# A change to a kernel

A Trainium2 kernel in raw Bass. Each change is traced through the code before it is run; then its result is given, and at the end why.

## The inputs

From the reference program:

~~~python
D_MODEL = 1024
BATCH = 1
SEQ = 512
DEPTH = 1
DEC_BATCH = 1
DEC_SEQ = 32
PAST_LEN = 256
CHUNK = 64
N_META = 16
ROPE_THETA = 500000.0
EPS = 1e-6
QBLOCK = 128
A_HEADS = 8
A_NOPE = 64
A_ROPE = 32
A_V = 64
A_QRANK = 256
A_KVRANK = 128
A_SCALE = (A_NOPE + A_ROPE) ** -0.5
B_HEADS = 8
B_HEAD_DIM = 64
B_ROT = B_HEAD_DIM // 4
B_SCALE = B_HEAD_DIM ** -0.5
IDX_HEADS = 8
IDX_DIM = 64
IDX_ROT = IDX_DIM // 4
IDX_TOPK = 256
IDX_W_SCALE = (IDX_HEADS * IDX_DIM) ** -0.5
PEER_HEADS = 8
PEER_DKEY = 128
N_KEYS = 128
N_EXPERTS = N_KEYS * N_KEYS
PEER_TOPK = 16
PEER_BLOCK = 256
IN_SPLITS = (A_QRANK, A_KVRANK, A_ROPE, B_HEADS * B_HEAD_DIM, B_HEAD_DIM, B_HEAD_DIM,
             IDX_HEADS * IDX_DIM, IDX_HEADS, IDX_DIM, D_MODEL, D_MODEL)
IN_COLS = A_QRANK + A_KVRANK + A_ROPE + B_HEADS * B_HEAD_DIM + 2 * B_HEAD_DIM + IDX_HEADS * IDX_DIM + IDX_HEADS + IDX_DIM + 2 * D_MODEL
kernel_name = 'hybrid_mla_dsa_peer_stream_step'
~~~

The reference program's inputs, by name, type and shape:

~~~text
x_prompt: float32 [1, 512, 1024]
x_sample: float32 [1, 32, 1024]
cache_a_latent: float32 [1, 1, 256, 128]
cache_a_kpe: float32 [1, 1, 256, 32]
cache_b_k: float32 [1, 1, 256, 64]
cache_b_v: float32 [1, 1, 256, 64]
cache_b_idx_k: float32 [1, 1, 256, 64]
meta_tokens: float32 [16, 1024]
ln1_g: float32 [1, 1024]
w_in: float32 [1, 1024, 3688]
a_q_norm_g: float32 [1, 256]
a_kv_norm_g: float32 [1, 128]
a_w_uq: float32 [1, 256, 768]
a_w_ukv: float32 [1, 128, 1024]
a_qk_g: float32 [1, 2, 96]
b_qk_g: float32 [1, 2, 64]
w_o_a: float32 [1, 512, 1024]
w_o_b: float32 [1, 512, 1024]
w_out: float32 [1, 1024, 1024]
ln2_g: float32 [1, 1024]
peer_wq: float32 [1, 1024, 1024]
peer_subkeys: float32 [1, 8, 2, 128, 64]
peer_u: float32 [1, 16384, 1024]
peer_v: float32 [1, 16384, 1024]
~~~

## The kernel

This version passes the check below. Parts that the changes do not touch are left out, as marked.

~~~python
import numpy as np
import concourse.bass as bass
from concourse import mybir
F32 = mybir.dt.float32
F32R = mybir.dt.float32r
BF16 = mybir.dt.bfloat16
U32 = mybir.dt.uint32
ALU = mybir.AluOpType
ACT = mybir.ActivationFunctionType
AX_X = mybir.AxisListType.X
P = 128
D = 1024
DC = D // P
SEQ, DEC, META, PAST = 512, 32, 16, 256
# ... lines 15 to 24 left out
H = 8
NOPE, ROPE, AV = 64, 32, 64
AQK = NOPE + ROPE
QRANK, KVRANK = 256, 128
HD = 64
# ... lines 30 to 41 left out
COLS = C_IW + H
PJ = COLS // 4
assert PJ * 4 == COLS and PJ <= 512
NKEY = 128
PH = 8
TOPE = 16
# ... lines 48 to 93 left out
def project(nc, io, m, sem):
    pl = Plan(nc, m.free)
# ... lines 96 to 106 left out
    pl = Plan(nc, m.ring + 2 * 4 * H * DEC)
# ... lines 108 to 119 left out
    ident = m.ident
# ... lines 121 to 128 left out
    with psum("ps_x", [P, DC, P]) as ps_x, psum("ps_pj", [P, 2, 512]) as ps_pj, \
# ... lines 130 to 135 left out
        s_step = sem("a_step")
# ... lines 137 to 155 left out
        s_qk = sem("a_qk")
# ... lines 157 to 169 left out
        before = {6: 5, 4: 6, 0: 4}
# ... lines 171 to 173 left out
        def _(sp):
            sp.dma_start(x2[0][0:DEC, :], io.x_sample[:, :]).then_inc(s_x[0], 16)
            sp.dma_start(x2[0][DEC:DEC + META, :], io.meta_tokens[:, :]).then_inc(s_x[0], 16)
            sp.dma_start(latc[:, :], io.lat_t[:, :]).then_inc(s_early, 16)
            sp.dma_start(w_ukv[:, :], io.w_ukv[:, :]).then_inc(s_early, 16)
            sp.dma_start(ln1[:, :], io.ln1[:, :]).then_inc(s_early, 16)
            sp.dma_start(gains[:, :], io.gains[:, :]).then_inc(s_early, 16)
            sp.dma_start(kpec[:, :, :], io.cache_kpe[:, :].rearrange("(a p) r -> p a r", p=P)).then_inc(s_early, 16)
            for c in range(4):
                sp.dma_start(w_tok[:, c, :, :], io.w_tok[c, :, :, :]).then_inc(s_win[c], 16)
            sp.dma_start(tabs[:, :, :], io.tabs[:, :, :]).then_inc(s_small, 16)
            sp.dma_start(qg[:, :], io.q_gain[:, :]).then_inc(s_small, 16)
            sp.dma_start(w_uq[:, :, :], io.w_uq[:, :, :]).then_inc(s_small, 16)
            sp.dma_start(x2[1][:, :], io.x_prompt[0:P, :]).then_inc(s_x[1], 16)
            for n, t in enumerate(FIRST):
                sp.wait_ge(s_norm, n + 1)
                buf = pr[n]
                for dst, c0, w in OUT_COLS:
# ... lines 192 to 194 left out
                    else:
                        sp.dma_start(io.new_s[dst][:, :], buf[0:DEC, c0:c0 + w]).then_inc(s_out[n], 16)
                        sp.dma_start(io.new_p[dst][0:META, :],
                                     buf[DEC:DEC + META, c0:c0 + w]).then_inc(s_out[n], 16)
            sp.wait_ge(s_out[0], 16 * 5 * 2)
            sp.wait_ge(s_out[1], 16 * 5)
        @block.gpsimd
        def _(pool):
            nc.gpsimd.memset(ident[:, :], 0.0).then_inc(s_ident, 1)
# ... lines 204 to 207 left out
        def _(act):
            act.dma_start(m.bik_at(KCACHE, PAST)[0:HD], io.bk_t[:, :]).then_inc(s_cache, 16)
            act.dma_start(m.bik_at(KCACHE, PAST)[HD:P], io.ik_t[:, :]).then_inc(s_cache, 16)
            for a in range(2):
                act.dma_start(m.vb_of(5 + a), io.cache_bv[P * a:P * (a + 1), :]).then_inc(s_cache, 16)
# ... lines 213 to 221 left out
            def tr_out(key):
                t, kind, g = key
# ... lines 224 to 250 left out
            def mm_out(t, kind):
                r = rows_of(t) if t < NT else P
                for j in range(2):
                    act.wait_ge(s_mm, mm_index[(t, kind, j)] + 1)
# ... lines 255 to 260 left out
                    else:
# ... lines 262 to 265 left out
                        nc.scalar.copy(m.va_of(t)[0:r, 4 * j:4 * j + 4, :], kv[:, :, NOPE:]).then_inc(s_mmc, 1)
# ... lines 267 to 303 left out
        def _(dve):
# ... lines 305 to 310 left out
            def x_scale(t):
                r, n = rows_of(t), nth[t]
                dve.wait_ge(s_x[n], 16 if t < 4 else 32)
                if n:
                    dve.wait_ge(s_xT, DC * n)
                step(v.tensor_tensor_reduce(out=xs[0:r, :], in0=x2[n][0:r, :], in1=x2[n][0:r, :],
                                            scale=1.0, scalar=0.0, op0=ALU.mult, op1=ALU.add,
                                            accum_out=stx[0:r, 0:1]), s_step)
                v.tensor_scalar(stx[:, 1:2], stx[:, 0:1], 1.0 / D, EPS, ALU.mult, ALU.add).then_inc(s_ms_x, 1)
                dve.wait_ge(s_rt_x, n + 1)
                step(v.reciprocal(stx[:, 3:4], stx[:, 2:3]), s_step)
                step(v.tensor_scalar(xs[0:r, :], x2[n][0:r, :], stx[0:r, 3:4], None, ALU.mult), s_xs)
# ... lines 323 to 387 left out
            def qk_norm(t):
# ... lines 389 to 419 left out
                if new:
                    tab = tabs[0:r, t, :]
                    rotate(q[:, :, NOPE:], tab[:, 0:ROPE], tab[:, ROPE:2 * ROPE], H, ROPE // 2).then_inc(s_qk, 1)
# ... lines 423 to 437 left out
        def _(pe):
            def x_transposes(t):
# ... lines 440 to 443 left out
                for c in range(DC):
                    nc.tensor.transpose(ps_x[:, c, 0:r], xs[0:r, P * c:P * (c + 1)],
                                        ident[0:r, 0:r]).then_inc(s_xT, 1)
# ... lines 447 to 458 left out
            def turn(key):
                t, kind, g = key
# ... lines 461 to 471 left out
                else:
                    pe.wait_ge(s_qk, turn_of[t] + 1)
# ... lines 474 to 519 left out
GROUP = 32
# ... lines 521 to 528 left out
KEEP = 32
# ... lines 530 to 532 left out
WRING = 4
UNITS = 3 * H
U = 2
PASSES = [(0, 1), (2,), (3,), (4,)]
NP = len(PASSES)
CHUNKS = 3 * DC + DC + 1 + PH + 2
# ... lines 539 to 546 left out
def first_block(i):
    return BLOCKS.index((i, 0))
# ... lines 549 to 564 left out
def ticks_at(b):
    p = b // SLOTS + 1
    if p >= NP:
# ... lines 568 to 571 left out
def places(nc, m):
    pl = Plan(nc, m.mid)
    m.buf_q = pl("bufq", [P, H, P])
    m.buf_b = pl("bufb", [P, H, P])
    m.free = pl.at
# ... lines 577 to 583 stand in the diff
    m.rel = pl("rel", [P, 2, KPROMPT])
    m.logit = pl("logit", [P, 2, KPROMPT])
    m.prob = pl("prob", [P, 2, KPROMPT])
    m.prob_t = pl("probT", [P, 2, 4, P])
    m.early = pl("early", [P, H, META])
    m.early_t = pl("earlyT", [P, P])
    m.best = pl("best", [P, 8])
    m.mx = pl("mx", [P, 2, 2])
    m.total = pl("total", [P, 2, H])
# ... lines 593 to 600 stand in the diff
    m.inv_n = pl("invn", [P, NSUMS])
    m.wch = [pl(f"wch{i}", [P, D]) for i in range(WRING)]
    m.sc = pl("sc", [P, GROUPS, PH2, 2, NKEY])
# ... lines 604 to 636 left out
    m.wide_mt = first("widemt", [P, DC, P + DEC])
    m.wide_sg = first("widesg", [P, 2, DC, P + DEC])
    assert first.at <= m.late
    first = Plan(nc, m.late)
    m.qh0 = first("qh0", [P, PH, DEC])
    m.sc0 = first("sc0", [P, 1, PH2, 2, NKEY])
    m.wide_h = first("wideh", [P, DC, P + DEC + META])
    m.key0 = first("key0", [P, 2, D])
    assert first.at <= m.cached, (first.at, m.cached)
def stream(nc, io, m, sem):
    vm, bias_a, bias_b, buf_q, buf_b, buf_h = m.vm, m.bias_a, m.bias_b, m.buf_q, m.buf_b, m.buf_h
    oab, qh, score = m.oab, m.qh, m.score
    rel, logit, prob = ([x[:, a, :] for a in range(2)] for x in (m.rel, m.logit, m.prob))
    prob_t = [m.prob_t[:, a, :, :] for a in range(2)]
    ln1, qg, px, pst, inv_n = m.ln1, m.qg, m.px, m.pst, m.inv_n
# ... lines 652 to 657 stand in the diff
    sq = m.rel[:, :, :].rearrange("p a k -> p (a k)")
    spin = m.logit[:, :, :].rearrange("p a k -> p (a k)")
    cq = m.prob[:, 0, 0:2 * P].rearrange("p (a k) -> p a k", a=2)
# ... lines 661 to 663 left out
    early, early_t, best, mx, total, inv, sg, part = m.early, m.early_t, m.best, m.mx, m.total, m.inv, m.sg, m.part
    xb, hrows, st, wch, sc, work, cand, top, val = m.xb, m.hrows, m.st, m.wch, m.sc, m.work, m.cand, m.top, m.val
# ... lines 666 to 669 left out
    qh0, sc0, wide_h, key0 = m.qh0, m.sc0, m.wide_h, m.key0
    hot = cand[:, :, :].rearrange("p h (i j) -> p (h i) j", i=TOPE)
    ident = m.ident
# ... lines 673 to 698 left out
    def keys(i):
        return META + P * (tile(i) + 1) if tile(i) < 4 else PAST + DEC
    def chunks(i):
        if tile(i) < 4:
            return [(META + P * j, P, j) for j in range(tile(i) + 1)]
        return [(0, P, 5), (P, P, 6), (PAST, DEC, 4)]
    def value(kind, h, r, j):
        return m.va_of(j)[0:r, h, :] if kind == "mla" else m.vb_of(j)[0:r, :]
# ... lines 707 to 711 left out
    def scored(i, u):
        q, nk = queries(i), keys(i)
# ... lines 714 to 719 stand in the diff
        q, nk = queries(i), keys(i)
        x = buf[0:q, 0:nk]
# ... lines 722 to 724 left out
    def heads_at(i):
        if i:
            return ps_f[:, 0:2, :].rearrange("p x (c k) -> p x c k", c=4)
        return ps_f[:, 2, 0:2 * 4 * DEC].rearrange("p (x c k) -> p x c k", x=2, c=4)
    def rows_at(i, c):
        return ps_f[:, c // 4, P * (c % 4):P * (c % 4) + P] if i else ps_f[:, 2, DEC * c:DEC * (c + 1)]
# ... lines 731 to 738 left out
    G_AT, Z_AT, O_AT, LN_AT, Q_AT = 0, 2 * DC, 3 * DC, 4 * DC, 4 * DC + 1
    ASKED = [PH2 * a + b for b in range(PH2) for a in range(GROUPS)]
# ... lines 741 to 748 stand in the diff
    def loads_of(p, j):
        return place[(p, j)] // WRING + 1
    def uses_of(p, j):
        n = place[(p, j)]
        return sum((j < K_AT and j != LN_AT) or j >= J_AT for _, j in loads[n % WRING:n + 1:WRING])
    def gate_at(p, k):
        n = 6 * len(PASSES[p])
        j, r = divmod(k, n)
        return (j, 0 if r == n // 3 else 1) if 0 <= j < DC and r in (n // 3, 2 * n // 3) else None
    def tanh_at(p, k):
        n = 6 * len(PASSES[p])
        j, r = divmod(k, n)
        return j if 0 <= j < DC and r == 2 * n // 3 + 1 else None
    psum = lambda name, shape: nc.psum_tensor(name, shape, F32)
    with psum("ps_h", [P, D]) as ps_h, psum("ps_v", [P, QD]) as ps_v, \
            psum("ps_f", [P, 5, 512]) as ps_f, nc.Block() as block:
# ... lines 765 to 770 stand in the diff
        s_xsn = sem("s_xsn")
        s_xt = sem("s_xt")
        s_ht = sem("s_ht")
# ... lines 774 to 785 left out
        s_pairc = sem("s_pairc")
        s_qk = sem("s_qk")
        s_qkt = sem("s_qkt")
        s_qkc = sem("s_qkc")
        s_new = sem("s_new")
        s_vm = sem("s_vm")
        s_x = [sem(f"s_x{a}") for a in range(2)]
        s_wl = [sem(f"s_wl{i}") for i in range(WRING)]
        s_wu = [sem(f"s_wu{i}") for i in range(WRING)]
        s_step = sem("s_step")
# ... lines 796 to 809 left out
        s_ot = sem("s_ot")
        s_otc = sem("s_otc")
        s_sig = sem("s_sig")
# ... lines 813 to 822 left out
        s_sc = sem("s_sc")
# ... lines 824 to 829 left out
        s_h = sem("s_h")
        s_xc = sem("s_xc")
# ... lines 832 to 841 left out
        def _(sp):
            def load(p, j, src, n=D):
                if place[(p, j)] >= WRING:
                    p0, j0 = loads[place[(p, j)] - WRING]
                    if j0 == LN_AT:
                        sp.wait_ge(s_xs, PASSES[p0][-1] + 1)
                    elif K_AT <= j0 < J_AT:
                        sp.wait_ge(s_key, blocks_through(p0) + 1)
                    else:
                        sp.wait_ge(s_wu[slot_of(p0, j0)], uses_of(p0, j0))
                sp.dma_start(wch[slot_of(p, j)][:, 0:n], src).then_inc(s_wl[slot_of(p, j)], 16)
            def load_gate(p, n):
                j, a = divmod(n, 2)
                load(p, G_AT + n, io.w_gate[DC * a + j, :, :, :].rearrange("p c k -> p (c k)"))
            def load_x(i):
                t = tile(i)
                if i >= 2:
                    sp.wait_ge(s_xc, first_block(i - 1))
                if t < 4:
                    sp.dma_start(xb[i % 2][:, :], io.x_prompt[P * t:P * (t + 1), :]).then_inc(s_x[i % 2], 16)
                else:
                    sp.dma_start(xb[i % 2][0:DEC, :], io.x_sample[:, :]).then_inc(s_x[i % 2], 16)
            for p, members in enumerate(PASSES):
                if p:
                    i, = members
                    t = tile(i)
                    sp.wait_ge(s_key, blocks_through(p - 1) + 1)
                    sp.dma_start(xin, io.x_prompt[P * t:P * (t + 1), :]).then_inc(s_xin, 16)
                    sp.wait_ge(s_av, 2 * H * i)
                    sp.dma_start(gains, io.gains[:, :]).then_inc(s_gt, 16)
# ... lines 872 to 895 stand in the diff
                for n in range(PH):
                    load(p, Q_AT + n, io.peer_wq[ASKED[n], :, :, :].rearrange("p c k -> p (c k)"))
                if p:
                    for r in range(2):
                        load(p, K_AT + r, io.keyb[r, :, :])
            for a in range(2):
                sp.wait_ge(s_out[a], 16 * GROUPS * ((NB + 1 - a) // 2))
            sp.wait_ge(s_new, 16 * 5 * (NP - 1))
        @block.gpsimd
        def _(pool):
# ... lines 906 to 911 stand in the diff
                    pool.wait_ge(s_pick, k // TOPE + 1)
                elif k == 0:
# ... lines 914 to 919 left out
                at = bass.IndirectOffsetOnAxis(ap=index[:, n % 2, k:k + 1].bitcast(U32), axis=0)
                pool.indirect_dma_start(rows[c % RING][:, :, :].rearrange("p a d -> p (a d)"), None,
# ... lines 922 to 937 stand in the diff
                    cols, deep = (512, 2) if c < 3 else (COLS - 3 * 512, DC)
                    w = use(p, J_AT + j)[:, 0:cols * deep].rearrange("p (c k) -> p c k", c=deep)
                    for b in range(deep):
                        k = 2 * (j % 4) + b
                        ins = nc.tensor.matmul(ps_f[:, 2 + c % 2, 0:cols], buf_h[:, k, :], w[:, b, :],
                                               start=(k == 0), stop=(k == DC - 1))
                    ins.then_inc(s_wu[slot_of(p, J_AT + j)], 1)
            def turn_latents(i):
                pe.wait_ge(s_latn, i - 1)
                for j, src in enumerate((pr[:, 0:P], pr[:, P:2 * P], pr[:, C_KV:C_KPE])):
                    ins = nc.tensor.transpose(ps_f[:, 4, P * j:P * (j + 1)], src, ident[:, :])
                ins.then_inc(s_lt, 1)
            def up(p, i):
                pe.wait_ge(s_ltc, i - 1)
                pe.wait_ge(s_prq, 4 * (i - 1))
                w = [use(p, U_AT + k) for k in range(2)]
                for j in range(2):
                    for k in range(2):
                        ins = nc.tensor.matmul(ps_f[:, 2 + j, 0:4 * AQK], cq[:, k, :], w[k][:, 4 * AQK * j:4 * AQK * (j + 1)],
# ... lines 957 to 962 stand in the diff
                ins.then_inc(s_wu[slot_of(p, V_AT)], 1)
            def turn_pairs(i):
                pe.wait_ge(s_norm, i - 1)
                pe.wait_ge(s_upc, 4 * (i - 1))
                for g in range(3):
                    for j, n in enumerate(range(4 * g, 4 * g + 4) if g < 2 else [H]):
                        ins = nc.tensor.transpose(ps_f[:, g, P * j:P * (j + 1)],
                                                  pr[:, C_B + 2 * HD * n:C_B + 2 * HD * (n + 1)], ident[:, :])
                    ins.then_inc(s_pair, 1)
            def turn_heads(i):
                pe.wait_ge(s_qk, i - 1)
                for bank, src, g in ((3, qf, 0), (4, qf, 1), (0, kf, 0), (1, kf, 1)):
                    if bank < 2:
                        pe.wait_ge(s_pairc, 3 * (i - 2) + bank + 1)
# ... lines 977 to 979 left out
            def scores(i, u):
                kind, h = unit(u)
                q, nk = queries(i), keys(i)
                if u == 0 and i >= 2:
                    pe.wait_ge(s_pairc, 3 * (i - 1))
# ... lines 985 to 1019 left out
            def turn_early(i, u):
# ... lines 1021 to 1023 left out
                nc.tensor.transpose(turned()[:, 0, :], early[:, :, :].rearrange("p h k -> p (h k)"),
                                    ident[:, :]).then_inc(s_pmt, 1)
            def values_early(i, u):
                e = earlies(i, u)
                pe.wait_ge(s_pmc, e + 1)
                nc.tensor.matmul(ps_f[:, 4, :], early_t[:, :], vm[:, e % 2, :], start=False, stop=True).then_inc(s_ave, 1)
            def values(i, u):
                kind, h = unit(u)
# ... lines 1032 to 1034 left out
                if h == 0:
# ... lines 1036 to 1038 left out
                    if i == 1 and kind == "mla":
                        pe.wait_ge(s_vm, 16 * 2 * H)
# ... lines 1041 to 1048 left out
            def turn_out(i):
                q = queries(i)
                pe.wait_ge(s_o, 2 * i + 2)
                for x in range(2):
                    for c in range(4):
                        ins = nc.tensor.transpose(heads_at(i)[:, x, c, 0:q], heads_of(i)[0:q, x, P * c:P * (c + 1)],
                                                  ident[0:q, 0:q])
                    ins.then_inc(s_ot, 1)
            def use(p, j):
                pe.wait_ge(s_wl[slot_of(p, j)], 16 * loads_of(p, j))
                return wch[slot_of(p, j)]
            def gate(p, j, a):
                n = width_of(p)
                if a == 0:
                    if DC * p + j:
                        pe.wait_ge(s_sig, DC * p + j)
                w = use(p, G_AT + 2 * j + a)[:, :].rearrange("p (c k) -> p c k", c=DC)
                for k in range(DC):
# ... lines 1067 to 1077 stand in the diff
                w = use(p, Z_AT + j)[:, :].rearrange("p (x c k) -> p x c k", x=2, c=4)
                for x in range(2):
                    for k in range(4):
                        ins = nc.tensor.matmul(blended(p, j)[:, x, :], w[:, x, k, :], ot_of(p)[:, x, k, 0:n],
                                               start=(k == 0), stop=(k == 3))
                ins.then_inc(s_wu[slot_of(p, Z_AT + j)], 1)
            def out(p, k):
                pe.wait_ge(s_mt, DC * (p + 1))
                w = use(p, O_AT + k)
# ... lines 1087 to 1095 left out
                ins.then_inc(s_wu[slot_of(p, O_AT + k)], 1)
# ... lines 1097 to 1104 left out
            def ask(p, n):
# ... lines 1106 to 1114 left out
                ins.then_inc(s_wu[slot_of(p, Q_AT + n)], 1)
            def key_scores(p, i, g, heads=range(PH2)):
                pe.wait_ge(s_qc, PH * p + GROUPS * (heads[-1] + 1))
                if heads[0]:
                    pe.wait_ge(s_sc, 1)
                if p:
                    w = [use(p, K_AT + r)[:, :].rearrange("p (h k) -> p h k", h=4) for r in range(2)]
                else:
                    pe.wait_ge(s_key0, 32)
# ... lines 1124 to 1131 left out
            def front(p):
                at, members = Ticks(p), PASSES[p]
                def due(k, lag, low=0):
                    w = (k - lag) // U
                    u = w % UNITS
                    return (members[w // UNITS], u) if k >= lag and (k - lag) % U == 0 and w < at.units and u >= low else None
                for k in range(-at.base, at.all):
                    x, i = k + START, members[0]
# ... lines 1140 to 1145 stand in the diff
                            turn_latents(i)
                        if x == 16:
                            up(p, i)
# ... lines 1149 to 1156 left out
                    if (x := due(k, 6, H)) and x[0] and x[1] % H == H - 1:
                        values_early(*x)
                    if x := due(k, 0):
# ... lines 1160 to 1167 stand in the diff
                    if at.mix <= k < at.mix + DC:
                        blend(p, k - at.mix)
# ... lines 1170 to 1172 left out
                    if k == at.rows:
                        for i in members:
# ... lines 1175 to 1179 left out
                    if k == at.key or k == at.key + 1:
                        for i in members:
# ... lines 1182 to 1185 left out
            def spread(n):
                i, g = BLOCKS[n]
                here = slice(GROUP * g, GROUP * (g + 1))
# ... lines 1189 to 1196 left out
                ins.then_inc(s_h, 1)
            def residual(n):
# ... lines 1199 to 1206 left out
                ins.then_inc(s_xc, 1)
# ... lines 1208 to 1217 left out
            for b in range(NCOL + LAG):
                if b % SLOTS == 0 and b // SLOTS + 1 < NP:
# ... lines 1220 to 1224 left out
                if b < NCOL:
                    for _ in range(ticks_at(b)):
                        next(ahead)
                    n = b // SG
                    if b % SG == SG - 1 and n + 1 < NB:
# ... lines 1230 to 1237 stand in the diff
                    act.wait_ge(s_mt, DC * p)
                last_w = J_AT + min(4 * c + 3, 12)
                act.wait_ge(s_wu[slot_of(p, last_w)], uses_of(p, last_w))
# ... lines 1241 to 1245 left out
            def latents_out(i):
                act.wait_ge(s_lt, i - 1)
                for j in range(2):
# ... lines 1249 to 1255 stand in the diff
                                   ps_f[:, 2 + j, 0:4 * AQK].rearrange("p (h c) -> p h c", h=4)).then_inc(s_upc, 1)
                for j in range(2):
                    kv = ps_f[:, j, :].rearrange("p (h c) -> p h c", h=4)
                    nc.scalar.copy(kf[:, 4 * j:4 * j + 4, 0:NOPE], kv[:, :, 0:NOPE])
                    nc.scalar.copy(m.va_of(tile(i))[:, 4 * j:4 * j + 4, :], kv[:, :, NOPE:]).then_inc(s_upc, 1)
# ... lines 1261 to 1263 left out
            def pairs_out(p, i):
                last_w = O_AT + DC - 1
                act.wait_ge(s_wu[slot_of(p - 1, last_w)], uses_of(p - 1, last_w))
                for g in range(3):
                    act.wait_ge(s_pair, 3 * (i - 2) + g + 1)
                    if g < 2:
                        nc.scalar.copy(buf_b[:, 4 * g:4 * g + 4, :],
                                       ps_f[:, g, :].rearrange("p (j k) -> p j k", j=4)).then_inc(s_pairc, 1)
                    else:
                        nc.scalar.copy(m.bik_at(META + P * tile(i), P), ps_f[:, 2, 0:P]).then_inc(s_pairc, 1)
            def heads_made(p, i):
                last_w = Z_AT + DC - 1
                act.wait_ge(s_wu[slot_of(p - 1, last_w)], uses_of(p - 1, last_w))
# ... lines 1277 to 1288 left out
            def exponential(i, u):
                kind, h = unit(u)
# ... lines 1291 to 1298 left out
                nc.scalar.activation(prob[a % 2][0:q, 0:nk], logit[a % 2][0:q, 0:nk], ACT.Exp,
                                     bias=mx[0:q, a % 2, 1:2], scale=A_SCALE if x == 0 else B_SCALE,
                                     accum_out=total[0:q, x, h:h + 1]).then_inc(s_prob, 1)
            def turned_out(i, u):
# ... lines 1303 to 1308 left out
                if i:
# ... lines 1310 to 1313 left out
                    nc.scalar.copy(early[:, u % H, :], prob[a % 2][:, 0:META]).then_inc(s_pm, 1)
# ... lines 1315 to 1325 left out
            def heads_out(p, i):
                q = queries(i)
                for x in range(2):
                    act.wait_ge(s_ot, 2 * i + (x + 1 if i else 2))
                    nc.scalar.copy(ot_of(p)[:, x, :, at_of(i)], heads_at(i)[:, x, :, 0:q]).then_inc(s_otc, 1)
# ... lines 1331 to 1339 stand in the diff
            def columns(p, i):
                q = queries(i)
                for j in range(2):
# ... lines 1343 to 1345 left out
                    else:
                        src = ps_f[:, 2, 4 * DEC * j:4 * DEC * (j + 1)].rearrange("p (c k) -> p c k", c=4)
                    nc.scalar.copy(h_of(p)[:, 4 * j:4 * j + 4, at_of(i)], src).then_inc(s_h2, 1)
            def asked(p, n):
                act.wait_ge(s_wu[slot_of(p, Q_AT + n)], uses_of(p, Q_AT + n))
# ... lines 1351 to 1353 left out
            def scores_out(i, g):
# ... lines 1355 to 1358 left out
                nc.scalar.copy(sc_of(i)[:, g, :, :, :].rearrange("p h a k -> p (h a k)"), ps_f[:, key_bank(i, g), :]
                               ).then_inc(s_sc, 1)
            def first_scores_out(h):
                act.wait_ge(s_key, h + 1)
                nc.scalar.copy(sc0[:, 0, h, :, :].rearrange("p a k -> p (a k)"),
                               ps_f[:, key_bank(0, 0), 2 * NKEY * h:2 * NKEY * (h + 1)]).then_inc(s_sc, 1)
            def front(p):
                at, members = Ticks(p), PASSES[p]
                def due(k, lag, low=0, high=UNITS):
                    w = (k - lag) // U
                    u = w % UNITS
                    here = k >= lag and (k - lag) % U == 0 and w < at.units and low <= u < high
                    return (members[w // UNITS], u) if here else None
                for k in range(-at.base, at.all):
                    x, i = k + START, members[0]
# ... lines 1374 to 1379 stand in the diff
                            root_latents(i)
                        if x == 14:
# ... lines 1382 to 1393 left out
                        turned_out(*x)
                    if x := due(k, 2, H):
# ... lines 1396 to 1403 stand in the diff
                    if k == at.res:
                        for i in members:
                            root(i)
                    if k == at.rows + 1:
                        for i in members:
# ... lines 1409 to 1415 left out
                    if k == at.key + 1 or k == at.key + 2:
                        for i in members:
# ... lines 1418 to 1427 left out
            def diagonals(c):
                s = c % KEEP
                act.wait_ge(s_arg, c // 2 + 1)
                nc.scalar.activation(tan[:, s:s + 2], arg[:, s:s + 2], ACT.Tanh, scale=TANH).then_inc(s_tan, 1)
                act.wait_ge(s_tan, c // 2 + 1)
                for j in range(2):
                    nc.scalar.activation(weight[:, s + j:s + j + 1], tan[:, s + j:s + j + 1], ACT.Identity,
                                         scale=lead[:, s + j:s + j + 1], bias=lead[:, s + j:s + j + 1]).then_inc(s_w, 1)
                for j in range(2):
# ... lines 1437 to 1439 left out
                    nc.scalar.activation(diag[:, (c + j) % DRING, :], sel[:, :], ACT.Copy,
                                         scale=weight[:, s + j:s + j + 1]).then_inc(s_diag, 1)
            def block_out(n):
# ... lines 1443 to 1447 left out
                act.wait_ge(s_yo, n + 1)
                t = tile(i)
# ... lines 1450 to 1462 stand in the diff
                first_softmax(h)
            for b in range(NCOL + LAG):
                if b % SLOTS == 0 and b // SLOTS + 1 < NP:
# ... lines 1466 to 1475 left out
                    block_out(b // SG - 1)
        @block.vector
# ... lines 1478 to 1500 stand in the diff
                for n, (lo, hi) in enumerate(((0, C_KV), (C_KV, C_KPE))):
                    step(v.tensor_tensor_reduce(out=sq[:, lo:hi], in0=pr[:, lo:hi], in1=pr[:, lo:hi], scale=1.0, scalar=0.0,
                                                op0=ALU.mult, op1=ALU.add, accum_out=pst[:, 0, n:n + 1]), s_step)
# ... lines 1504 to 1512 left out
            def pair_sums(i):
                dve.wait_ge(s_prq, 4 * (i - 1))
                v.tensor_tensor_reduce(out=sq[:, C_KPE:C_B], in0=pr[:, C_KPE:C_B], in1=pr[:, C_KPE:C_B], scale=1.0, scalar=0.0,
# ... lines 1516 to 1593 left out
            def logits(i, u):
                kind, h = unit(u)
# ... lines 1596 to 1604 left out
                step(v.tensor_tensor_reduce(out=shaped(i, logit[a % 2]), in0=scored(i, u), in1=bias, scale=1.0, scalar=NEG,
                                            op0=ALU.add, op1=ALU.max, accum_out=mx[0:q, a % 2, 0:1]), s_logit)
                v.tensor_scalar(mx[0:q, a % 2, 1:2], mx[0:q, a % 2, 0:1],
                                -(A_SCALE if kind == "mla" else B_SCALE), None, ALU.mult).then_inc(s_max, 1)
            def normalise(i, u):
                kind, _ = unit(u)
                q, x = queries(i), 0 if kind == "mla" else 1
# ... lines 1612 to 1616 left out
                if i >= 2:
                    dve.wait_ge(s_ot, 2 * i)
                step(v.tensor_tensor(heads_of(i)[0:q, x, :].rearrange("p (h c) -> p h c", h=H),
                                     ps_f[0:q, 4, :].rearrange("p (h c) -> p h c", h=H),
# ... lines 1621 to 1627 stand in the diff
                step(v.tensor_tensor(mt_of(p)[:, j, 0:n], part[:, 0, 0:n], part[:, 1, 0:n], ALU.add), s_mt)
            def residual(p, i):
                q = queries(i)
                x, sums = xb[i % 2], st[:, i % 2, :]
                dve.wait_ge(s_x[i % 2], 16 * (i // 2 + 1))
                if i >= 2:
                    dve.wait_ge(s_h, first_block(i - 1))
                last_w = O_AT + DC - 1
                dve.wait_ge(s_wu[slot_of(p, last_w)], uses_of(p, last_w))
# ... lines 1637 to 1646 left out
                v.tensor_scalar(sums[:, 1:2], sums[:, 0:1], 1.0 / D, EPS, ALU.mult, ALU.add).then_inc(s_ms, 1)
# ... lines 1648 to 1655 left out
            def front(p):
                at, members = Ticks(p), PASSES[p]
                def due(k, lag, low=0, high=UNITS):
                    w = (k - lag) // U
                    u = w % UNITS
                    here = k >= lag and (k - lag) % U == 0 and w < at.units and low <= u < high
                    return (members[w // UNITS], u) if here else None
                for k in range(-at.base, at.all):
                    x, i = k + START, members[0]
                    if k < 0:
                        if x == 2:
                            x_sum(i)
                        if x == 4:
# ... lines 1669 to 1674 stand in the diff
                            latent_norm(i)
                        if x == 16:
                            pair_sums(i)
# ... lines 1678 to 1719 left out
            def choose(n, part_no):
                i, g = BLOCKS[n]
                if part_no < 4:
                    h, a = part_no // 2, part_no % 2
                    if part_no == 0:
                        dve.wait_ge(s_sc, n + 2)
# ... lines 1726 to 1760 left out
            def first_choose(h):
                here = slice(TOPE * h, TOPE * (h + 1))
                dve.wait_ge(s_sc, h + 1)
# ... lines 1764 to 1789 left out
            def dot(c):
                n, k = c // SG, c % SG
                if k == 0:
                    dve.wait_ge(s_h, n + 1)
                dve.wait_ge(s_uv[c % RING], 16 * (c // RING + 1))
                u = rows[c % RING][:, 0, :]
                v.tensor_tensor_reduce(out=u, in0=u, in1=ps_h[:, :], scale=1.0, scalar=0.0, op0=ALU.mult, op1=ALU.add,
                                       accum_out=dots[:, c % KEEP:c % KEEP + 1]).then_inc(s_dot, 1)
# ... lines 1798 to 1832 left out
def hybrid_step(nc, io):
    m = Names()
    m.end = 229344
    pl = Plan(nc, BASE)
    m.ident = pl("ident", [P, P])
# ... lines 1838 to 1846 left out
    pl = Plan(nc, m.cached)
# ... lines 1848 to 1862 left out
    def va_of(t):
        return va[:, t, :, :] if t < 4 else va_c[:, t - 4, :, :]
    def vb_of(t):
# ... lines 1866 to 1871 stand in the diff
def rotary_tables():
    pos = np.concatenate([META + np.arange(SEQ), PAST + np.arange(DEC), np.arange(META)]).astype(np.float32)
# ... lines 1874 to 1883 left out
def lay_out(x):
# ... lines 1885 to 1897 left out
    w_o = np.stack([rows(a["w_o_a"][0]), rows(a["w_o_b"][0])])
    subkeys = a["peer_subkeys"][0]
    keyb = np.zeros((PH, 2, HD, 2, NKEY), np.float32)
# ... lines 1901 to 1930 left out
    io = Names()
# ... lines 1932 to 1936 left out
        io.__dict__[name] = t
# ... lines 1938 to 1940 left out
    io.y_prompt, io.y_sample = outs["y_prompt"], outs["y_sample"]
    io.new_p = [outs[f"new_p_{i}"] for i in range(5)]
    io.new_s = [outs[f"new_s_{i}"] for i in range(5)]
# ... lines 1944 to 1947 left out
~~~

## The check

Each version is built for the chip and then run in the instruction-level simulator with its race detector on. The run must end, and the outputs must be finite and agree with the reference within bounds. A version can fail by a data race, a semaphore race, a deadlock, NaN or inf, wrong values, a read of memory that it has not written, or a refusal by the build. The simulator fills memory that was never written with NaN and refuses most reads of bytes that still belong to an earlier tile.

## Change 1, to the kernel above

~~~diff
--- before.py
+++ after.py
@@ -577,7 +577,8 @@
     m.vm = pl("vm", [P, 2, H * AV])
     m.bias_a = pl("biasA", [P, KPROMPT])
     m.bias_b = pl("biasB", [P, KPROMPT])
-    m.buf_h = pl("bufh", [P, DC, P])
+    m.trio = pl("trio", [P, 3, D])
+    m.buf_h = m.trio[:, 0, :].rearrange("p (c k) -> p c k", c=DC)
     m.oab = pl("oab", [P, 2, H * AV])
     m.qh = pl("qh", [P, PH, P])
     m.score = pl("score", [P, KPROMPT])
@@ -593,8 +594,8 @@
     m.inv = pl("inv", [P, H])
     m.sg = pl("sg", [P, 2, DC, P])
     m.part = pl("part", [P, 2, P + DEC])
-    m.xb = [pl(f"xb{i}", [P, D]) for i in range(2)]
-    m.hrows = [pl(f"hrows{i}", [P, D]) for i in range(2)]
+    m.xb = [m.trio[:, 2, :], pl("xb1", [P, D])]
+    m.hrows = [m.trio[:, 1, :], pl("hrows1", [P, D])]
     m.st = pl("st", [P, 2, 4])
     m.px = pl("px", [P, 4])
     m.pst = pl("pst", [P, 3, NSUMS])
@@ -652,6 +653,8 @@
     pr = m.sg[:, :, :, :].rearrange("p a j k -> p (a j k)")[:, 0:COLS]
     pairs = pr[:, C_B:C_BV].rearrange("p (n k) -> p n k", n=NPAIR)
     xin = m.qh[:, :, :].rearrange("p h k -> p (h k)")
+    trio = m.trio[:, :, :].rearrange("p i (c k) -> p i c k", c=DC)
+    stage = m.qh[:, :, :].rearrange("p (s a i) k -> p s a (i k)", s=2, a=2)
     junk = m.oab[:, :, :].rearrange("p x c -> p (x c)")
     qf = junk[:, 0:H * AQK].rearrange("p (h c) -> p h c", h=H)
     kf = xin[:, 0:H * AQK].rearrange("p (h c) -> p h c", h=H)
@@ -714,6 +717,12 @@
         if wide(i):
             return ps_f[0:q, 0:2, 0:nk // 2]
         return ps_f[0:q, u % 2, 0:nk]
+    def raw(i, early=False):
+        return xin if not early else hrows[0] if i == 3 else xb[0]
+    def column_rows(i, early=False):
+        return trio[:, i - 2 if early else 0, :, :]
+    def nth_x(i, early=False):
+        return i - 1 if early or i == 2 else i + 1
     def earlies(i, u):
         return 2 * (i - 1) + (u - H) // H
     def shaped(i, buf):
@@ -741,8 +750,9 @@
     K_AT = Q_AT + PH
     J_AT = CHUNKS
     U_AT, V_AT = J_AT + 13, J_AT + 15
-    loads = [(p, j) for p in range(NP)
-             for j in (list(range(J_AT, V_AT + 1)) + list(range(CHUNKS)) if p else range(K_AT))]
+    loads = [(0, j) for j in range(K_AT)]
+    loads += [(p, j) for p in range(1, NP)
+              for j in list(range(J_AT, V_AT + 1)) + list(range(G_AT if p == 1 else Z_AT, CHUNKS))]
     place = {x: n for n, x in enumerate(loads)}
     def slot_of(p, j):
         return place[(p, j)] % WRING
@@ -765,6 +775,10 @@
         s_zero = sem("s_zero")
         s_key0 = sem("s_key0")
         s_xin = sem("s_xin")
+        s_xe = [sem(f"s_xe{a}") for a in range(2)]
+        s_half = sem("s_half")
+        s_keep = sem("s_keep")
+        s_sgl = sem("s_sgl")
         s_gt = sem("s_gt")
         s_msx = sem("s_msx")
         s_rtx = sem("s_rtx")
@@ -872,24 +886,58 @@
                     sp.dma_start(tab, io.tabs[:, t, :]).then_inc(s_gt, 16)
                     for n in range(13):
                         load(p, J_AT + n, io.w_row[n, :, :])
+                        if p == 1 and n == WRING - 1:
+                            sp.wait_ge(s_h, 1)
+                            sp.dma_start(raw(3, True), io.x_prompt[P * 2:P * 3, :]).then_inc(s_xe[0], 16)
+                            sp.wait_ge(s_xc, 1)
+                            sp.dma_start(raw(4, True), io.x_prompt[P * 3:P * 4, :]).then_inc(s_xe[1], 16)
                     for k in range(2):
                         load(p, U_AT + k, io.w_uq[:, k, :], H * AQK)
                     load(p, V_AT, io.w_ukv[:, :])
                     for n in range(WRING):
-                        load_gate(p, n)
+                        if p == 1:
+                            load_gate(p, n)
+                        else:
+                            load(p, Z_AT + n, io.w_o[n, :, :])
                     sp.wait_ge(s_norm, p)
                     for dst, c0, w in OUT_COLS:
                         sp.dma_start(io.new_p[dst][META + P * t:META + P * (t + 1), :], pr[:, c0:c0 + w]).then_inc(s_new, 16)
-                    load_x(i)
+                    if p >= 2:
+                        sp.wait_ge(s_new, 16 * 5 * p)
+                        sp.wait_ge(s_pairc, 3 * p)
+                        sp.wait_ge(s_qk, p)
+                        sp.wait_ge(s_keep, 16 * DC)
+                        sp.dma_start(sg[:, :, :, :], io.keep_g[p - 2, :, :, :, :]).then_inc(s_sgl, 16)
+                        load_x(i)
                 else:
                     for n in range(WRING):
                         load_gate(p, n)
                     for i in members:
                         load_x(i)
-                for n in range(WRING, 2 * DC):
-                    load_gate(p, n)
-                for j in range(DC):
-                    load(p, Z_AT + j, io.w_o[j, :, :])
+                    for r in range(2):
+                        sp.dma_start(key0[:, r, :], io.keyb[r, :, :]).then_inc(s_key0, 16)
+                if p == 0:
+                    for n in range(WRING, 2 * DC):
+                        load_gate(p, n)
+                    for j in range(DC):
+                        load(p, Z_AT + j, io.w_o[j, :, :])
+                if p == 1:
+                    for n in range(WRING, 2 * DC + DC):
+                        if n < 2 * DC:
+                            load_gate(p, n)
+                        else:
+                            load(p, Z_AT + n - 2 * DC, io.w_o[n - 2 * DC, :, :])
+                        if n % 2 == 1 and (n - 5) // 2 < DC:
+                            j = (n - 5) // 2
+                            sp.wait_ge(s_sig, DC * p + j + 1)
+                            sp.dma_start(io.keep_g[:, :, :, j, :].rearrange("i p a k -> p a i k"),
+                                         stage[:, j % 2, :, :].rearrange("p a (i k) -> p a i k", i=2)).then_inc(s_keep, 16)
+                        if n == 2 * DC + WRING - 1:
+                            sp.wait_ge(s_wu[slot_of(p, G_AT + 2 * DC - 1)], uses_of(p, G_AT + 2 * DC - 1))
+                            load_x(members[0])
+                if p >= 2:
+                    for j in range(WRING, DC):
+                        load(p, Z_AT + j, io.w_o[j, :, :])
                 for k in range(DC):
                     load(p, O_AT + k, io.w_out[k, :, :])
                 load(p, LN_AT, io.ln2[:, :])
@@ -906,6 +954,11 @@
             nc.gpsimd.memset(vm[:, :, :], 0.0).then_inc(s_zero, 1)
             nc.gpsimd.iota(num[:, :], [[1, TOPE]], base=0, channel_multiplier=0,
                            allow_small_or_imprecise_dtypes=True).then_inc(s_num, 1)
+            pool.wait_ge(s_zero, 1)
+            for h in range(H):
+                here, cols = slice(META * h, META * (h + 1)), slice(AV * h, AV * (h + 1))
+                pool.dma_start(vm[here, 0, cols], m.va_of(4)[DEC:DEC + META, h, :]).then_inc(s_vm, 16)
+                pool.dma_start(vm[here, 1, cols], m.vb_of(4)[DEC:DEC + META, :]).then_inc(s_vm, 16)
             for c in range(NCOL):
                 n, k = c // SG, c % SG
                 if n == 0 and k in (0, TOPE):
@@ -922,16 +975,20 @@
                                         io.peer_uv[:, :], at).then_inc(s_uv[c % RING], 16)
         @block.tensor
         def _(pe):
-            def turn_x(i):
-                pe.wait_ge(s_xsn, i - 1)
-                pe.wait_ge(s_sc, first_block(i) + 1)
+            def turn_x(i, early=False):
+                x = nth_x(i, early)
+                pe.wait_ge(s_xsn, x)
+                if early:
+                    pe.wait_ge(s_ht, 2 * (x - 1))
+                else:
+                    pe.wait_ge(s_sc, first_block(i) + 1)
                 for c in range(DC):
-                    ins = nc.tensor.transpose(rows_at(i, c), xin[:, P * c:P * (c + 1)], ident[:, :])
+                    ins = nc.tensor.transpose(rows_at(i, c), raw(i, early)[:, P * c:P * (c + 1)], ident[:, :])
                     if c % 4 == 3:
                         ins.then_inc(s_xt, 1)
             def projection(p, i, c, n):
                 if n == 0:
-                    pe.wait_ge(s_ht, 2 * (i - 1))
+                    pe.wait_ge(s_ht, 2 * nth_x(i))
                     if c >= 2:
                         pe.wait_ge(s_prq, 4 * (i - 2) + c - 1)
                 for j in (4 * c + 2 * n, 4 * c + 2 * n + 1) if c < 3 else (12,):
@@ -957,6 +1014,8 @@
                                                start=(k == 0), stop=(k == 1))
                         if j == 1:
                             ins.then_inc(s_wu[slot_of(p, U_AT + k)], 1)
+                if p == 1:
+                    pe.wait_ge(s_ht, 2 * nth_x(4, True))
                 w = use(p, V_AT)
                 for j in range(2):
                     ins = nc.tensor.matmul(ps_f[:, j, :], lat, w[:, 512 * j:512 * (j + 1)], start=True, stop=True)
@@ -1067,11 +1126,23 @@
                     ins = nc.tensor.matmul(gated(p)[:, a, :], w[:, k, :], h_of(p)[:, k, 0:n],
                                            start=(k == 0), stop=(k == DC - 1))
                 ins.then_inc(s_wu[slot_of(p, G_AT + 2 * j + a)], 1)
+            def gates_of_three(j, a):
+                if a == 0:
+                    if j == 0:
+                        pe.wait_ge(s_ht, 2 * nth_x(4, True))
+                    pe.wait_ge(s_sig, DC + j)
+                else:
+                    pe.wait_ge(s_half, j + 1)
+                w = use(1, G_AT + 2 * j + a)[:, :].rearrange("p (c k) -> p c k", c=DC)
+                for k in range(DC):
+                    ins = nc.tensor.matmul(ps_f[:, 3, 0:3 * P].rearrange("p (i k) -> p i k", i=3), w[:, k, :],
+                                           trio[:, :, k, :], start=(k == 0), stop=(k == DC - 1))
+                ins.then_inc(s_wu[slot_of(1, G_AT + 2 * j + a)], 1)
             def blend(p, j):
                 n = width_of(p)
                 if j == 0:
                     pe.wait_ge(s_otc, 2 * (PASSES[p][-1] + 1))
-                if j == 1:
+                if j == 1 and p < 2:
                     pe.wait_ge(s_sig, DC * (p + 1))
                 if j >= 2:
                     pe.wait_ge(s_mt, DC * p + j - 1)
@@ -1140,6 +1211,8 @@
                     if k < 0:
                         if x == 5:
                             turn_x(i)
+                        if p == 1 and x in (8, 11):
+                            turn_x(i + (x - 5) // 3, True)
                         if 7 <= x < 14:
                             projection(p, i, (x - 7) // 2, (x - 7) % 2)
                         if x == 13:
@@ -1160,8 +1233,10 @@
                         scores(*x)
                     if x := due(k, 3, H):
                         turn(*x)
-                    if x := gate_at(p, k):
+                    if p == 0 and (x := gate_at(p, k)):
                         gate(p, *x)
+                    if p == 1 and (x := gate_at(p, k)):
+                        gates_of_three(*x)
                     if k == at.turn:
                         for i in members:
                             turn_out(i)
@@ -1230,8 +1305,8 @@
                         spread(n + 1)
         @block.scalar
         def _(act):
-            def root_x(i):
-                act.wait_ge(s_msx, i - 1)
+            def root_x(i, early=False):
+                act.wait_ge(s_msx, nth_x(i, early))
                 nc.scalar.activation(px[:, 2:3], px[:, 1:2], ACT.Sqrt).then_inc(s_rtx, 1)
             def projected(p, i, c):
                 if c == 0:
@@ -1249,7 +1324,7 @@
                     nc.scalar.activation(cq[:, j, :], ps_f[:, 4, P * j:P * (j + 1)], ACT.Copy, scale=qg[:, j:j + 1])
                 nc.scalar.copy(lat, ps_f[:, 4, 2 * P:3 * P]).then_inc(s_ltc, 1)
             def up_out(p, i):
-                act.wait_ge(s_xt, 2 * (i - 1))
+                act.wait_ge(s_xt, 2 * nth_x(i))
                 act.wait_ge(s_wu[slot_of(p, V_AT)], uses_of(p, V_AT))
                 for j in range(2):
                     nc.scalar.copy(qf[:, 4 * j:4 * j + 4, :],
@@ -1331,9 +1406,16 @@
             def tanh_gates(p, j):
                 last_w = G_AT + 2 * j + 1
                 act.wait_ge(s_wu[slot_of(p, last_w)], uses_of(p, last_w))
-                if j == 0 and p:
-                    act.wait_ge(s_new, 16 * 5 * p)
                 nc.scalar.activation(sg_of(p)[:, :, j, 0:width_of(p)], gated(p), ACT.Tanh, scale=0.5).then_inc(s_sig, 1)
+            def tanh_of_three(j, a):
+                last_w = G_AT + 2 * j + a
+                act.wait_ge(s_wu[slot_of(1, last_w)], uses_of(1, last_w))
+                if j == 0 and a == 0:
+                    act.wait_ge(s_new, 16 * 5)
+                if j >= 2 and a == 0:
+                    act.wait_ge(s_keep, 16 * (j - 1))
+                nc.scalar.activation(sg[:, a, j, :], ps_f[:, 3, 0:P], ACT.Tanh, scale=0.5)
+                nc.scalar.activation(stage[:, j % 2, a, :], ps_f[:, 3, P:3 * P], ACT.Tanh, scale=0.5).then_inc(s_sig if a else s_half, 1)
             def root(i):
                 act.wait_ge(s_ms, i + 1)
                 nc.scalar.activation(st[:, i % 2, 2:3], st[:, i % 2, 1:2], ACT.Sqrt).then_inc(s_rt, 1)
@@ -1374,6 +1456,8 @@
                     if k < 0:
                         if x == 3:
                             root_x(i)
+                        if p == 1 and x in (6, 9):
+                            root_x(i + (x - 3) // 3, True)
                         if x in (9, 11, 13, 15):
                             projected(p, i, (x - 9) // 2)
                         if x == 11:
@@ -1396,8 +1480,10 @@
                         exponential(*x)
                     if x := due(k, 1, 0, H):
                         relu(*x)
-                    if (x := tanh_at(p, k)) is not None:
+                    if p == 0 and (x := tanh_at(p, k)) is not None:
                         tanh_gates(p, x)
+                    if p == 1 and (x := gate_at(p, k - 1)):
+                        tanh_of_three(*x)
                     if k == at.turn + 1:
                         for i in members:
                             heads_out(p, i)
@@ -1450,13 +1536,6 @@
                 for a in range(GROUPS):
                     dst = io.y_prompt[P * t + GROUP * g:P * t + GROUP * (g + 1), :] if t < 4 else io.y_sample[:, :]
                     act.dma_start(dst[:, QD * a:QD * (a + 1)], yo[GROUP * a:GROUP * (a + 1), n % 2, :]).then_inc(s_out[n % 2], 16)
-            act.wait_ge(s_zero, 1)
-            for h in range(H):
-                here, cols = slice(META * h, META * (h + 1)), slice(AV * h, AV * (h + 1))
-                act.dma_start(vm[here, 0, cols], m.va_of(4)[DEC:DEC + META, h, :]).then_inc(s_vm, 16)
-                act.dma_start(vm[here, 1, cols], m.vb_of(4)[DEC:DEC + META, :]).then_inc(s_vm, 16)
-            for r in range(2):
-                act.dma_start(key0[:, r, :], io.keyb[r, :, :]).then_inc(s_key0, 16)
             for _ in front(0):
                 pass
             for h in range(PH2):
@@ -1478,23 +1557,29 @@
         def _(dve):
             step = Chain(dve)
             v = nc.vector
-            def x_sum(i):
-                dve.wait_ge(s_xin, 16 * (i - 1))
-                dve.wait_ge(s_ot, 2 * i)
-                step(v.tensor_tensor_reduce(out=junk, in0=xin, in1=xin, scale=1.0, scalar=0.0, op0=ALU.mult, op1=ALU.add,
-                                            accum_out=px[:, 0:1]), s_step)
+            def x_sum(i, early=False):
+                if early:
+                    dve.wait_ge(s_xe[i - 3], 16)
+                else:
+                    dve.wait_ge(s_xin, 16 * (i - 1))
+                if not early:
+                    dve.wait_ge(s_ot, 2 * i)
+                step(v.tensor_tensor_reduce(out=junk, in0=raw(i, early), in1=raw(i, early), scale=1.0, scalar=0.0, op0=ALU.mult,
+                                            op1=ALU.add, accum_out=px[:, 0:1]), s_step)
                 v.tensor_scalar(px[:, 1:2], px[:, 0:1], 1.0 / D, EPS, ALU.mult, ALU.add).then_inc(s_msx, 1)
-            def x_scale(i):
-                dve.wait_ge(s_rtx, i - 1)
+            def x_scale(i, early=False):
+                dve.wait_ge(s_rtx, nth_x(i, early))
                 step(v.reciprocal(px[:, 3:4], px[:, 2:3]), s_step)
-                step(v.tensor_scalar(xin, xin, px[:, 3:4], None, ALU.mult), s_xsn)
-            def x_columns(p, i):
+                step(v.tensor_scalar(raw(i, early), raw(i, early), px[:, 3:4], None, ALU.mult), s_xsn)
+            def x_columns(p, i, early=False):
                 if p >= 2:
                     last_w = Q_AT + PH - 1
                     dve.wait_ge(s_wu[slot_of(p - 1, last_w)], uses_of(p - 1, last_w))
+                if early:
+                    dve.wait_ge(s_xt, 2 * nth_x(i, early))
                 for j in range(2):
-                    dve.wait_ge(s_xt, 2 * (i - 2) + j + 1)
-                    v.tensor_tensor(buf_h[:, 4 * j:4 * j + 4, :], ps_f[:, j, :].rearrange("p (c k) -> p c k", c=4),
+                    dve.wait_ge(s_xt, 2 * nth_x(i, early) - 1 + j)
+                    v.tensor_tensor(column_rows(i, early)[:, 4 * j:4 * j + 4, :], ps_f[:, j, :].rearrange("p (c k) -> p c k", c=4),
                                     last(ln1[:, 4 * j:4 * j + 4], P), ALU.mult).then_inc(s_ht, 1)
             def latent_sums(i):
                 dve.wait_ge(s_prq, 4 * (i - 2) + 1)
@@ -1621,7 +1706,10 @@
                                      last(inv[0:q, :], AV), ALU.mult), s_o)
             def merged(p, j):
                 n = width_of(p)
-                dve.wait_ge(s_sig, DC * p + j + 1)
+                if p < 2:
+                    dve.wait_ge(s_sig, DC * p + j + 1)
+                else:
+                    dve.wait_ge(s_sgl, 16 * (p - 1))
                 dve.wait_ge(s_wu[slot_of(p, Z_AT + j)], uses_of(p, Z_AT + j))
                 step(v.scalar_tensor_tensor(out=part[:, :, 0:n], in0=sg_of(p)[:, :, j, 0:n], scalar=1.0,
                                             in1=blended(p, j), op0=ALU.add, op1=ALU.mult), s_step)
@@ -1669,6 +1757,12 @@
                             x_scale(i)
                         if x == 6:
                             x_columns(p, i)
+                        if p == 1 and x in (5, 8):
+                            x_sum(i + (x - 2) // 3, True)
+                        if p == 1 and x in (7, 10):
+                            x_scale(i + (x - 4) // 3, True)
+                        if p == 1 and x in (9, 12):
+                            x_columns(p, i + (x - 6) // 3, True)
                         if x == 10:
                             latent_sums(i)
                         if x == 12:
@@ -1866,6 +1960,7 @@
         return vb[:, t, :] if t < 4 else vb_c[:, t - 4, :]
     m.kt_of, m.bik_of, m.kt_at, m.bik_at, m.va_of, m.vb_of = kt_of, bik_of, kt_at, bik_at, va_of, vb_of
     sem = nc.alloc_semaphore
+    io.keep_g = nc.dram_tensor("keep_g", (2, P, 2, DC, P), F32, kind="Internal").ap()
     places(nc, m)
     project(nc, io, m, sem)
     stream(nc, io, m, sem)
~~~

### Trace

1. Hunks in order.
- `trio` [P,3,D] replaces `buf_h`, `xb[0]` and `hrows[0]`.
- Views `trio` and `stage` (over `qh`) are added, then the helpers `raw`, `column_rows`, `nth_x`.
- `loads` loses the gate chunks of passes 2 and 3.
- New semaphores: `s_xe`, `s_half`, `s_keep`, `s_sgl`.
- SP gets early x loads, stores to `keep_g`, reloads of `sg`, and the `key0` loads.
- Pool gets the `vm` DMAs.
- PE gets early `turn_x`, a wait in `up`, and `gates_of_three` in PSUM bank 3.
- ACT gets early `root_x` and `tanh_of_three`; its `vm` and `key0` DMAs go.
- DVE gets the early x chain and a new wait in `merged`.
- `keep_g` is an Internal DRAM tensor.

2. Space. `trio` holds 3 x 4096 bytes a partition, exactly the three 4096-byte buffers it replaces. Growth is nil.

3. Load order against `loads`. Pass 1 lists J 0..15, then 0..42. SP issues 13 + 2 + 1, gates 0..3, then n = 4..23 (gates 4..15, Z 0..7), then O, LN, Q, K. Pass 2 lists J 0..15, then Z onward; SP issues Z 0..3, then Z 4..7. Both match, so the `place` and `uses_of` counts hold.

4. Numbering of x. `nth_x` gives 1 for tile 2, then 2 and 3 for early 3 and 4, then 4 and 5 for the later tiles 3 and 4. `s_msx`, `s_rtx` and `s_xsn` rise once each, `s_xt` and `s_ht` twice. `projection` for i=2 waits for `s_ht` 2, for i=3 for 8. Correct.

5. Early x buffers. Does `raw(3, True)` = `hrows[0]` overwrite live rows? SP waits `s_h` 1, raised by `spread(0)`, whose block is the sole one of i=0. `xb[0]` waits `s_xc` 1. `x_columns` writes over its own raw rows, but first waits `s_xt` for both halves (4 for tile 3, 6 for tile 4). Closed.

6. Banks 0 and 1. Early `turn_x` waits `s_ht` 2*(x-1): 2, then 4, so the prior contents have been read. `up` waits `s_ht` 6 before its `ps_f[:, j, :]` matmuls, which keeps it off the last early columns. `junk` written by early `x_sum` precedes `qf` in `up_out`, through the same `s_ht` and then the V_AT use count.

7. Could the SP wait on `s_xc` stall PE? J chunks 4 and later sit behind `sp.wait_ge(s_xc, 1)`, and PE wants chunk 4 at x=9. PE must issue `residual(0)` before that tick. The loop lines that place it, with `LAG` and `SLOTS`, are left out, so this remains possible and unproved.

8. Moved DMAs. The `vm` DMAs now follow `pool.wait_ge(s_zero, 1)` on Pool, whose total of 16*2*H is still awaited. `key0` still reaches 32. `va_of(4)` is made by the preceding block. No fault shows.

9. `gates_of_three`. The output is 384 fp32 in bank 3, under 512. Gate (j,1) waits `s_half` j+1; gate (j+1,0) waits `s_sig` 8+j+1. Both are raised by the second activation of ACT, after the first has read. The bank has one party at a time here. `stage` has shape [P,2,2,256], matching the activation's 256 columns.

10. After the gates, `load_x(2)` waits for the use of gate 15 before it overwrites `trio[:,2]`; `residual` waits for the last O chunk before `hrows[0]` is rewritten. Closed. For passes 2 and 3, `sg` is reloaded after `s_new`, `s_pairc`, `s_qk` and the full `s_keep` of 128, and `merged` waits `s_sgl` 16, then 32.

11. Reuse of `stage[:, j % 2]`. ACT waits `act.wait_ge(s_keep, 16 * (j - 1))` for j >= 2, meant as "store j-2 has finished reading". SP runs, at n = 2j+5, `sp.wait_ge(s_sig, DC * p + j + 1)` and then the store with `.then_inc(s_keep, 16)`. Question: can another store contribute to that count?

12. By hand. Store 0 issues at n=5 once `s_sig` is 9. Store 1 issues at n=7 after loads 6 and 7 and once `s_sig` is 10. No line on SP waits for store 0 between them. ACT reaches j=2, a=0 after raising `s_sig` to 10, and waits for `s_keep` 16. Both stores can then be in flight on this one semaphore. The same holds at j=5: the wait is 64, with stores 3 and 4 possibly open. At j=7 the wait is 96, with stores 5 and 6 possibly open.

13. Does a single SP queue order them? The Trainium skill's DMA page says completion is not FIFO per issuing engine, and that two DMAs in flight sharing one semaphore let the later one's early engine increments fill the count. So 16 can be made of parts of stores 0 and 1, while store 0 still reads `stage[:, 0]`. The wait can be met by different increments. The weight loads avoid this through `s_wl` per slot, and the x loads through `s_x` per parity; `s_keep` is one semaphore for two slots.

14. Does another path force store j-2 to finish first? ACT at j also waits for the use of gate chunk 2j. Its load was issued at n=2j, before store j-2 at n=2j+1. That proves nothing about the store. PE's waits on `s_sig` and `s_half` follow ACT, not the store. The suspicion is not closed.

15. A related place: stores 6 and 7 read `stage`, which is `qh`. Pass 1's `asked` on ACT writes `qh` in lines the diff leaves alone, which cannot wait on the new `s_keep`. Only SP waits for 128, in pass 2. The Q chunk load comes later on the same queue, which orders completion no better. A data race is thus also possible, later than j=2.

16. Weighing. The `s_keep` wait at j=2 is the earliest fault the printed lines establish; the `qh` overlap comes later in the same pass, and the `s_xc` stall rests on unseen lines. If the detector orders DMAs of one queue by issue, both open places would close. By the stated hardware order they stay open, so a semaphore race on `s_keep` is the likely first failure.

Verdict before the run: it fails with a semaphore race (chance of passing: 32 in 100).

### Result

The version failed with a semaphore race.

~~~text
SemaphoreRace: Activation (I-9754) waits for semaphore $140 s_keep >= 16, which can be met by SP (I-960) (incremented it to 16) and also by SP (I-966) (incremented it to 32): on hardware the wait may pass after either.
~~~

## Trying a fix

Steps 11 to 13 found it: Activation I-9754 is the j = 2 wait for 16 on s_keep, $140; SP I-960 and I-966 are stores 0 and 1. Each slot needs its own count. Step 15's qh reuse needs every store finished before pass 1's Q chunks load.

~~~diff
--- before.py
+++ after.py
@@ -778,5 +778,5 @@
         s_xe = [sem(f"s_xe{a}") for a in range(2)]
         s_half = sem("s_half")
-        s_keep = sem("s_keep")
+        s_keep = [sem(f"s_keep{a}") for a in range(2)]
         s_sgl = sem("s_sgl")
         s_gt = sem("s_gt")
@@ -907,5 +907,4 @@
                         sp.wait_ge(s_pairc, 3 * p)
                         sp.wait_ge(s_qk, p)
-                        sp.wait_ge(s_keep, 16 * DC)
                         sp.dma_start(sg[:, :, :, :], io.keep_g[p - 2, :, :, :, :]).then_inc(s_sgl, 16)
                         load_x(i)
@@ -932,8 +931,10 @@
                             sp.wait_ge(s_sig, DC * p + j + 1)
                             sp.dma_start(io.keep_g[:, :, :, j, :].rearrange("i p a k -> p a i k"),
-                                         stage[:, j % 2, :, :].rearrange("p a (i k) -> p a i k", i=2)).then_inc(s_keep, 16)
+                                         stage[:, j % 2, :, :].rearrange("p a (i k) -> p a i k", i=2)).then_inc(s_keep[j % 2], 16)
                         if n == 2 * DC + WRING - 1:
                             sp.wait_ge(s_wu[slot_of(p, G_AT + 2 * DC - 1)], uses_of(p, G_AT + 2 * DC - 1))
                             load_x(members[0])
+                    for a in range(2):
+                        sp.wait_ge(s_keep[a], 16 * (DC // 2))
                 if p >= 2:
                     for j in range(WRING, DC):
@@ -1414,5 +1415,5 @@
                     act.wait_ge(s_new, 16 * 5)
                 if j >= 2 and a == 0:
-                    act.wait_ge(s_keep, 16 * (j - 1))
+                    act.wait_ge(s_keep[j % 2], 16 * (j // 2))
                 nc.scalar.activation(sg[:, a, j, :], ps_f[:, 3, 0:P], ACT.Tanh, scale=0.5)
                 nc.scalar.activation(stage[:, j % 2, a, :], ps_f[:, 3, P:3 * P], ACT.Tanh, scale=0.5).then_inc(s_sig if a else s_half, 1)
~~~

Store j follows s_sig of gate j, raised after that gate's wait, so no uncounted store of its parity can be open. Each semaphore ends at 64. SP waits for both before the O and Q chunks, which covers qh, the later xin loads and the reads of keep_g. The wait adds no cycle, since all eight stores are already issued. One extra semaphore and a hidden fault in left-out lines remain the risks. Chance of passing: 70 in 100.

The patched version passed the check.

The run confirms that one count per slot, whose uncounted stores are all issued after the wait, cures the race; it was not run on a chip. The moved SP wait, tested by no run alone, adds more order than needed: it holds the O loads until all eight stores have completed, which only the reload of `keep_g` requires. "needs every store finished" is false: in each ring the Q chunk's write follows the store's read. The write in `asked` was guessed from left-out lines.

## Why change 1 failed

The rule, when several DMAs count on one semaphore: for a wait for at least a count, an increment that it did not count must be ordered after the wait, or after the increments that it counted. The message shows two increments that can each meet the wait; that of store 1, which the wait does not count, is ordered after neither the wait nor the increment of store 0.

Before the change there was no staging slot: `tanh_gates` wrote the gates straight into `sg_of(p)`, and each pass computed its own.

A chip could be harmed too: ACT could overwrite slot 0 while store 0 still reads it, and `keep_g`, reloaded as the gates of passes 2 and 3, would be wrong. Not run on a chip.

The trace in hindsight. The forecast was right, and by the reported cause: steps 11 to 13 decided it. Steps 4 and 5 write tile where the code has the index `i`: `raw(3, True)` is loaded from `x_prompt[P * 2:P * 3, :]`, which is tile 2.

Step 7 rested on left-out lines; the patched version keeps `sp.wait_ge(s_xc, 1)` and ends, so that doubt closes. Step 15 also rested on them, since the body of `asked` is not printed, and its "orders completion no better" misses what counts here. A store only reads `stage`, and within one ring a later packet's write comes after an earlier packet's read. The stores and the Q chunks both have 128 partitions outermost and go out on the SP queue, so both use the same 16 rings. A Q chunk that has fully landed therefore means that the stores issued before it have finished reading `stage`. Step 16's claim that both places stay open by the hardware order holds for `s_keep` alone.

To carry over. When several DMAs count on one semaphore, check at each wait whether an increment that it does not count is ordered after the wait, or after the increments that it counts. One queue does not order DMA completions, so where neither holds, give each slot its own count, or let the issuer wait for one DMA before it issues the next.
